# A change to a kernel

A Trainium2 kernel in raw Bass. Each change is traced through the code before it is run; then its result is given, and at the end why.

## The inputs

From the reference program:

~~~python
D_MODEL = 1024
BATCH = 1
SEQ = 512
DEPTH = 1
DEC_BATCH = 8
DEC_SEQ = 1
PAST_LEN = 4096
PAGE_SIZE = 128
MIX_WIDTH = D_MODEL
POOL_WIDTH = MIX_WIDTH // 2
POOL_GROUPS = 4
POOL_GROUP_DIM = POOL_WIDTH // POOL_GROUPS
POOL_WINDOWS = (2, 4, 8, 16)
POOL_BUF = max(POOL_WINDOWS) - 1
MLSTM_WIDTH = MIX_WIDTH - POOL_WIDTH
MLSTM_HEADS = 4
MLSTM_HEAD_DIM = MLSTM_WIDTH // MLSTM_HEADS
MLSTM_CHUNK = 64
N_MEM = 256
CA_HEADS = 4
CA_HEAD_DIM = D_MODEL // CA_HEADS
N_GROUPS = 4
EXPERTS_PER_GROUP = 4
N_EXPERTS = N_GROUPS * EXPERTS_PER_GROUP
TOP_K = 2
D_EXPERT = D_MODEL // 4
ALPHA = (2 * DEPTH) ** 0.25
BETA = (8 * DEPTH) ** -0.25
LN_EPS = 1e-5
GATE_OFF = POOL_WIDTH + 4 * MLSTM_WIDTH
IN_COLS = GATE_OFF + 2 * MLSTM_HEADS
kernel_name = "hymba_pool_mlstm_memxattn_hmoe_step"
F32 = jnp.float32
~~~

The reference program's inputs, by name, type and shape:

~~~text
x_prompt: float32 [1, 512, 1024]
x_sample: float32 [8, 1, 1024]
mem_prompt: float32 [1, 256, 1024]
cache_pool: float32 [1, 8, 15, 512]
state_mlstm_C: float32 [1, 8, 4, 128, 128]
state_mlstm_n: float32 [1, 8, 4, 128]
state_mlstm_m: float32 [1, 8, 4]
cache_mem_k: float32 [1, 8, 256, 4, 256]
cache_mem_v: float32 [1, 8, 256, 4, 256]
emb_ln_g: float32 [1024]
emb_ln_b: float32 [1024]
w_in: float32 [1, 1024, 2568]
b_i: float32 [1, 4]
b_f: float32 [1, 4]
pool_w: float32 [1, 4, 128, 128]
pool_scale: float32 [1, 512]
mlstm_norm_g: float32 [1, 512]
w_out: float32 [1, 1024, 1024]
ln1_g: float32 [1, 1024]
ln1_b: float32 [1, 1024]
ca_wq: float32 [1, 1024, 1024]
ca_wk: float32 [1, 1024, 1024]
ca_wv: float32 [1, 1024, 1024]
ca_wo: float32 [1, 1024, 1024]
ln2_g: float32 [1, 1024]
ln2_b: float32 [1, 1024]
w_gr: float32 [1, 1024, 4]
b_gr: float32 [1, 4]
w_er: float32 [1, 1024, 16]
b_er: float32 [1, 16]
w_gate: float32 [1, 16, 1024, 256]
w_up: float32 [1, 16, 1024, 256]
w_down: float32 [1, 16, 256, 1024]
ln3_g: float32 [1, 1024]
ln3_b: float32 [1, 1024]
~~~

## The kernel

This version passes the check below. Parts that the changes do not touch are left out, as marked.

~~~python
import numpy as np
import concourse.bass as bass
from concourse import mybir
from contextlib import ExitStack
F32 = mybir.dt.float32
BF16 = mybir.dt.bfloat16
U32 = mybir.dt.uint32
I32 = mybir.dt.int32
ALU = mybir.AluOpType
ACT = mybir.ActivationFunctionType
AX = mybir.AxisListType.X
D = 1024
NP_, NS = 512, 8
NTOK = NP_ + NS
NT = 5
TR = NTOK // NT
LAST = NP_ - (NT - 1) * TR
KC = D // 128
H, HD = 4, 128
PW = 512
NPOOL = 15
NM = 256
CE = 256
NE, NG, EG = 16, 4, 4
DE = 256
C = 128
# ... lines 27 to 33 stand in the diff
GRP = [(0, 3 * TR), (3 * TR, 2 * TR)]
COLS = 316
PADC = 16
BIG = -3.0e38
def rows_of(t):
    return LAST if t == NT - 1 else TR
# ... lines 40 to 49 left out
def layer_kernel(nc, a, o):
    (o_xp, o_xs, o_ppool, o_pC, o_pn, o_pm, o_pmk, o_pmv, o_spool, o_sC, o_sn, o_sm) = o
    ctx = ExitStack()
    with ctx:
        def sb(name, shape, dt=F32):
            return ctx.enter_context(nc.sbuf_tensor(name, shape, dt))
        def sem(name):
            return ctx.enter_context(nc.semaphore(name))
# ... lines 58 to 62 left out
        x2_d = dram("x2_d", [NTOK, D])
        lst_d = dram("lst_d", [NE * R, LW], U32)
        acc_d = dram("acc_d", [NTOK + R, D])
        lst_e = lst_d.rearrange("(r e) w -> r e w", e=NE)
        xn = sb("xn", [128, NT, D])
        xT = sb("xT", [128, KC, NTOK])
        wring = sb("wring", [128, WR, KC, 512])
        con = sb("con", [128, COLS])
        gb = sb("gb", [128, 2, D])
# ... lines 72 to 91 left out
        ps = [ctx.enter_context(nc.psum_tensor(f"ps{i}", [128, 512], F32)) for i in range(8)]
        RING_A, RING_D, MBANK = ps[0:3], ps[3:6], ps[6:8]
        ident = con[:, 0:128]
# ... lines 95 to 119 left out
        kw = gb[:, 0, 0:640].rearrange("p (t k) -> p t k", t=NT)
        Cout = gb[:, 1, 0:512].rearrange("p (b k) -> p b k", b=2)
        kvr = view(0, 6144, "p (s m d) -> p s m d", s=3, m=2)
# ... lines 123 to 129 stand in the diff
        xturn = view(9376, NT * D, "p (t k q) -> p t k q", t=NT, k=KC)
        xg = view(6304, 3072, "p (s d) -> p s d", s=3)
        xgT = view(9376, 3072, "p (s k c) -> p s k c", s=3, k=KC)
# ... lines 133 to 139 left out
        ctxs = smp[:, 2048:2304]
        Es = poolw[0:32, 0:2, :].rearrange("p a b -> p (a b)")
        sS = poolw[:, 2, 0:64].rearrange("p (m r) -> p m r", m=2)
# ... lines 143 to 146 left out
        mx4 = sb("mx4", [128, 12])
# ... lines 148 to 150 left out
        dst = sb("dst", [TR, 2, NT], U32)
        tokg = smp[0:TR, 1024:1024 + 2 * LW * NT].rearrange("p (t k w) -> p t k w", t=NT, k=2)
# ... lines 153 to 160 left out
        act_full, act_free, dve_full, dve_free = sem("act_full"), sem("act_free"), sem("dve_full"), sem("dve_free")
        dve_step, act_step, pool_step = sem("dve_step"), sem("act_step"), sem("pool_step")
        mem_in = [sem(f"mem_in{m}") for m in range(2)]
        wk_in = [sem(f"wk_in{q}") for q in range(3)]
# ... lines 165 to 174 stand in the diff
        mb_full, wexp_done, sel_done = sem("mb_full"), sem("wexp_done"), sem("sel_done")
        c_out, un_out, sn_out = [sem(f"c_out{i}") for i in range(2)], sem("un_out"), sem("sn_out")
        sig_done = sem("sig_done")
# ... lines 178 to 183 left out
        hs_var, hs_rstd, hs_ready = sem("hs_var"), sem("hs_rstd"), sem("hs_ready")
        sq2_out, kq_done = sem("sq2_out"), sem("kq_done")
# ... lines 186 to 192 stand in the diff
        mask_ready, dst_ready, lst_zero, lst_out, idx_in = [sem(s) for s in ("mask_ready", "dst_ready", "lst_zero", "lst_out", "idx_in")]
        xg_in = [sem(f"xg_in{i}") for i in range(3)]
# ... lines 195 to 207 left out
        at, used = {}, {}
        def wcols(w, c0, n=512):
            return w[0].rearrange("(k p) c -> p k c", p=128)[:, :, c0:c0 + n]
        BLOCKS = [("wk0", wcols(a["ca_wk"], 0)), ("wk1", wcols(a["ca_wk"], 512)),
# ... lines 212 to 218 left out
        BI = {name: i for i, (name, _) in enumerate(BLOCKS)}
# ... lines 220 to 227 left out
        def add_windows(add, g, link):
            src = uT[:, g]
            for j in range(g + 1):
# ... lines 231 to 234 left out
                src = d
            return ins
        @block.tensor
        def _(pe):
            na, nd = [0], [0]
            def bank_a():
                k = na[0]
                na[0] += 1
                if k >= 3:
                    pe.wait_ge(act_free, k - 2)
                return RING_A[k % 3]
            def bank_d():
                k = nd[0]
                nd[0] += 1
                if k >= 3:
                    pe.wait_ge(dve_free, k - 2)
                return RING_D[k % 3]
# ... lines 252 to 270 left out
            for m in range(2):
                pe.wait_ge(mem_in[m], 16)
                for q in range(2):
# ... lines 274 to 276 left out
                    last.then_inc(act_full, 1)
            pe.wait_ge(act_free, 4)
            for name in ("wk0", "wk1", "wv0", "wv1"):
                w = wring[:, 0] if name == "wk0" else use_block(name)
                for m in range(2):
# ... lines 282 to 289 left out
                    last.then_inc(act_full, 1)
# ... lines 291 to 296 left out
            last.then_inc(dve_full, 1)
            pe.wait_ge(act_free, 8)
            for m in range(2):
                for q in range(2):
                    bk = bank_a()
                    for k in range(4):
                        last = nc.tensor.transpose(bk[:, k * 128:k * 128 + 128], mkn[:, m, (4 * q + k) * 128:(4 * q + k + 1) * 128], ident)
                    last.then_inc(act_full, 1)
            def transpose_x(t, ready):
                pe.wait_ge(ready, t + 1)
                for q in range(2):
                    bk = bank_a()
# ... lines 309 to 314 stand in the diff
            pe.wait_ge(wgr_in, 64)
            for c0, cn in GRP:
                bk = bank_a()
                contract(bk[0:36, 0:cn], lambda k: wg[:, k, :], lambda k: xT[:, k, c0:c0 + cn]).then_inc(act_full, 1)
            project("q", range(4))
            project("k", range(4))
            qk_groups = na[0]
            w = use_block("v")
            for t in range(NT):
                bk = bank_d()
                contract(bk[0:TR, :], lambda k: xT[:, k, t * TR:t * TR + TR], lambda k: w[:, k, :]).then_inc(dve_full, 1)
# ... lines 326 to 335 left out
            nc.tensor.transpose(bk[0:NS, 44:48], frow[:, NP_:NTOK], ident[0:4, 0:4]).then_inc(dve_full, 1)
            at["gcol"] = nd[0]
            pe.wait_ge(act_free, qk_groups)
            for src in (qT, kT):
# ... lines 340 to 342 left out
                last.then_inc(dve_full, 1)
# ... lines 344 to 347 left out
            last.then_inc(dve_full, 1)
# ... lines 349 to 351 left out
            def scores(h):
# ... lines 353 to 481 left out
            pe.wait_ge(act_free, na[0])
            project("wq0", range(4), groups=GRP[1:2])
            project("wq1", range(4), groups=GRP[1:2])
            pe.wait_ge(act_free, na[0])
            for q in range(2):
# ... lines 487 to 489 left out
                last.then_inc(act_full, 1)
            at["sample q"] = na[0]
            project("wq1", range(4), groups=GRP[0:1])
            pe.wait_ge(act_free, na[0])
            NQ = NT * 4
            def attend(n):
# ... lines 496 to 499 left out
                last.then_inc(act_full, 1)
                at["attend", n] = na[0]
            def transpose_probs(n):
                pe.wait_ge(prob_ready, n + 1)
# ... lines 504 to 506 left out
                last.then_inc(act_full, 1)
                at["probs", n] = na[0]
            def context(h, ec, group):
                c0, cn = group
                bk = bank_a()
                for m in range(2):
                    last = mm(bk[:, 0:cn], mv[:, m, h * CE + ec * 128:h * CE + ec * 128 + 128], paT[:, h, m, c0:c0 + cn], start=(m == 0), stop=(m == 1))
                last.then_inc(act_full, 1)
            for n in range(NQ):
                attend(n)
                if n >= 3:
                    transpose_probs(n - 3)
                if n >= 16:
# ... lines 520 to 542 stand in the diff
                for b in samples:
                    n = NS + b
                    pe.wait_ge(kv_in[n % 3], 16 * (n // 3 + 1))
                    for m in range(2):
                        for h in range(4):
                            last = mm(CTX[32 * h:32 * h + 32, 0:CE], paz[:, m, 4 * b + h, :], kvr[:, n % 3, m, h * CE:h * CE + CE],
                                      start=(b + m == 0), stop=(b == NS - 1 and m == 1))
# ... lines 550 to 560 stand in the diff
                at["router", t] = na[0]
            def router_rows(t):
                pe.wait_ge(act_free, at["router", t])
                bk = bank_d()
                nc.tensor.transpose(bk[0:TR, 0:20], lgT[:, t % 2, :], ident[0:20, 0:20]).then_inc(dve_full, 1)
                at["router rows", t] = nd[0]
            def count_choices(n):
                a0, a1 = ROUTED[n]
                pe.wait_ge(mask_ready, n + 1)
                bk = bank_d()
                for t in range(a0, a1 + (a1 == NT)):
                    for i in range(min(t + 1, NT)):
# ... lines 573 to 604 stand in the diff
            def turn_rows(e, s, k):
                if not (isinstance(e, int) and e == 0):
# ... lines 607 to 609 left out
                for q in range(2):
                    for j in range(4):
                        kk = 4 * q + j
                        last = nc.tensor.transpose(ps[q][:, j * C:j * C + C], xg[:, s, kk * 128:kk * 128 + 128], ident)
# ... lines 614 to 677 left out
        def _(sp):
            def block_load(i):
                if i >= WR:
                    sp.wait_ge(*used[i - WR])
                sp.dma_start(wring[:, i % WR], BLOCKS[i][1]).then_inc(blk_in[i % WR], 16)
            def kv_load(n):
                if n >= 3:
                    if n - 3 < NS:
                        sp.wait_ge(k_used, n - 2)
                    else:
                        sp.wait_ge(v_used, n - 3 - NS + 1)
                sp.dma_start(kvr[:, n % 3], kv_src[n].rearrange("(m p) h e -> p m (h e)", p=128)).then_inc(kv_in[n % 3], 16)
# ... lines 690 to 696 left out
            for q in range(4):
                sp.dma_start(wring[:, 0, 2 * q:2 * q + 2, :], BLOCKS[0][1][:, 2 * q:2 * q + 2, :]).then_inc(wk_in[q] if q < 3 else blk_in[0], 16)
            block_load(1)
            xp = a["x_prompt"][0]
            for t in range(NT):
                sp.dma_start(xn[0:rows_of(t), t, :], xp[t * TR:t * TR + rows_of(t), :]).then_inc(x_in, 16)
            sp.dma_start(xn[LAST:TR, NT - 1, :], a["x_sample"][:, 0, :]).then_inc(x_in, 16)
            sp.dma_start(gb[:, 0, :], a["emb_ln_g"].partition_broadcast(128)).then_inc(emb_in, 16)
            sp.dma_start(gb[:, 1, :], a["emb_ln_b"].partition_broadcast(128)).then_inc(emb_in, 16)
            block_load(2)
            sp.dma_start(cache, a["cache_pool"][0].rearrange("b r c -> (b r) c")).then_inc(cache_in, 16)
            for i in range(3, BI["wc0"] + 1):
                block_load(i)
# ... lines 710 to 716 stand in the diff
                    sp.wait_ge(kq_done, b - 3)
# ... lines 718 to 730 stand in the diff
                sp.wait_ge(*used[NB - WR + e])
                expert_load(e, e)
# ... lines 733 to 743 left out
            with sp.If(over > 0):
                sp.wait_ge(gu_full, NE)
                sp.wait_ge(lst_out, 16 * 2 * NT)
                sp.wait_ge(y_full, NE)
                with sp.Fori(0, NE) as e:
# ... lines 749 to 752 left out
                    for c in range(1, NCH):
# ... lines 754 to 757 left out
                        sp.dma_start(list1.bitcast(U32).unsqueeze(1), lst_e[c * C:c * C + C, bass.ds(e, 1), :]).then_inc(ov_idx, 16)
                sp.wait_ge(ov_go, NE * (NCH - 1) + 1)
            for s in range(3):
# ... lines 761 to 774 stand in the diff
            for i in range(2):
                sp.wait_ge(c_out[i], 64)
# ... lines 777 to 779 left out
            sp.wait_ge(sn_out, 16)
        @block.scalar
        def _(act):
            nf = [0]
            steps = [0]
            A = nc.scalar.activation
            def full():
                k = nf[0]
                nf[0] += 1
                act.wait_ge(act_full, k + 1)
                return RING_A[k % 3]
            def link(ins):
                steps[0] += 1
                ins.then_inc(act_step, 1)
                act.wait_ge(act_step, steps[0])
            act.dma_start(con[:, :], a["consts"]).then_inc(con_in, 16)
            for m in range(2):
                for q in range(2):
                    bk = full()
                    A(memT[:, 4 * q:4 * q + 4, m * 128:m * 128 + 128], bk[:, :].rearrange("p (k c) -> p k c", k=4), ACT.Copy).then_inc(act_free, 1)
            for name, dstn in (("k", mkn), ("v", mv)):
                for hf in range(2):
                    for m in range(2):
                        bk = full()
                        A(dstn[:, m, hf * 512:hf * 512 + 512], bk[:, :], ACT.Copy).then_inc(act_free, 1)
                        act.wait_ge(act_free, nf[0])
                        out = (o_pmk if name == "k" else o_pmv)[0, 0].rearrange("(m p) h e -> p m (h e)", p=128)
                        act.dma_start(out[:, m, hf * 512:hf * 512 + 512], dstn[:, m, hf * 512:hf * 512 + 512]).then_inc(mk_out if name == "k" else mv_out, 16)
            for m in range(2):
                for q in range(2):
                    bk = full()
                    A(mkT[:, 4 * q:4 * q + 4, m * 128:m * 128 + 128], bk[:, :].rearrange("p (k c) -> p k c", k=4), ACT.Copy).then_inc(act_free, 1)
            def take_x(t):
                for q in range(2):
                    bk = full()
                    A(xT[:, 4 * q:4 * q + 4, t * TR:t * TR + TR], bk[:, 0:4 * TR].rearrange("p (k c) -> p k c", k=4), ACT.Copy).then_inc(act_free, 1)
# ... lines 816 to 884 left out
            for g in range(4):
                for c0, cn in GRP:
                    bk = full()
                    A(mixT[:, g, c0:c0 + cn], bk[:, 0:cn], ACT.Copy, scale=colv[:, g:g + 1]).then_inc(act_free, 1)
# ... lines 889 to 897 left out
            for q in range(2):
                bk = full()
                A(qs2[:, q * 512:q * 512 + 512], bk[0:NS, :], ACT.Copy).then_inc(act_free, 1)
            take_queries(1, GRP[0:1])
            def take_context(h, ec, group, samples):
                c0, cn = group
                bk = full()
                cn -= samples
                A(ctxT[:, 2 * h + ec, c0:c0 + cn], bk[:, 0:cn], ACT.Copy).then_inc(act_free, 1)
            def take_probs(n):
# ... lines 908 to 932 stand in the diff
                    act.wait_ge(dve_full, at["router rows", t - 2])
                A(lgT[:, t % 2, :], bk[0:20, 0:TR], ACT.Identity, bias=colv[0:20, 10:11]).then_inc(act_free, 1)
            def route_exp(n):
                r = rt[:, ROUTED[n][0]:ROUTED[n][1], :]
# ... lines 937 to 951 stand in the diff
                A(xgT[:, s, 0:4, :], ps[0][:, :].rearrange("p (k c) -> p k c", k=4), ACT.Copy).then_inc(xgT_act, 1)
            def expert_exp(e, s):
# ... lines 954 to 956 left out
                A(sgm[:, 0, :], GU[s][:, 0:2 * C], ACT.Exp, scale=-1.0).then_inc(sgm_ready, 1)
            def expert_out(e, s, k):
# ... lines 959 to 962 left out
                A(ysb[:, s, 0:512], ps[4][:, :], ACT.Copy, scale=gate3[:, s:s + 1]).then_inc(y_act, 1)
# ... lines 964 to 966 left out
            for t in range(NT):
                A(xn[0:TR, t, :], xn[0:TR, t, :], ACT.Copy, scale=ALPHA).then_inc(xa_ready, 1)
                act.wait_ge(xa_ready, t + 1)
                act.dma_start(acc_d[t * TR:t * TR + TR, :], xn[0:TR, t, :]).then_inc(acc_out, 16)
# ... lines 971 to 1003 left out
        def _(dve):
            V = nc.vector
            nf = [0]
            steps = [0]
            def full():
                k = nf[0]
                nf[0] += 1
                dve.wait_ge(dve_full, k + 1)
                return RING_D[k % 3]
            def link(ins):
                steps[0] += 1
                ins.then_inc(dve_step, 1)
                dve.wait_ge(dve_step, steps[0])
# ... lines 1017 to 1056 left out
            for t in range(NT):
                bk = full()
                src = bk[0:TR, :].rearrange("p (h c) -> p h c", h=H)
# ... lines 1060 to 1203 left out
            head_norm2(3)
            carried(6)
            take_heads(3)
# ... lines 1207 to 1219 stand in the diff
                    dve.wait_ge(dve_free, nf[0])
                    if q == 0:
                        statistics(t, 0)
                norm(t, signal, first_known=True)
            dve.wait_ge(gb_in, 32)
            residual(0, x1_ready)
            carried(7)
            residual(1, x1_ready)
            bk = full()
            ck = P[0:NS, 10964:10964 + 512]
            link(V.tensor_tensor(v4(ck), v4(bk[0:NS, :]), b4(sg8[:, 16:20]), ALU.mult))
            V.tensor_tensor(vsn, vsn, ck, ALU.add).then_inc(dve_free, 1)
            dve.wait_ge(dve_free, nf[0])
# ... lines 1233 to 1245 left out
            residual(2, x1_ready)
            bk = full()
            for h in range(H):
                last = V.scalar_tensor_tensor(mixT[:, 4 + h, NP_:NTOK], bk[:, h * NS:h * NS + NS], colv[:, 4 + h:5 + h], sgT[:, h, NP_:NTOK], ALU.mult, ALU.mult)
            last.then_inc(dve_free, 1)
            residual(3, x1_ready)
            residual(4, x1_ready)
            NQ = NT * 4
# ... lines 1254 to 1267 stand in the diff
                V.tensor_reduce(mx4[0:TR, n % 4:n % 4 + 1], RING_A[k % 3][0:TR, 0:NM], AX, ALU.max, negate=True).then_inc(nmax_done, 1)
# ... lines 1269 to 1298 stand in the diff
                r, T = rt[:, a0:a1, :], a1 - a0
                one = {name: r[:, :, 88 + i:89 + i] for i, name in enumerate(("gmax", "m1", "m2", "acc", "pg", "xx"))}
                return r, T, one
            def choose(n):
                r, T, one = routing(n)
                gmax, m1, m2, acc = one["gmax"], one["m1"], one["m2"], one["acc"]
                g, e16, gx, og, o1, o2, ein = [r[:, :, lo:hi] for lo, hi in ((0, 4), (4, 20), (20, 24), (24, 28), (28, 32), (32, 36), (36, 40))]
                O1, O2, tmp = [r[:, :, lo:lo + 16].rearrange("p t (g j) -> p t g j", g=NG) for lo in (40, 56, 72)]
                sc4 = lambda x: x.broadcast_to([TR, T, 4])
                by_group = lambda x: x.unsqueeze(3).broadcast_to([TR, T, NG, EG])
                by_expert = lambda x: x.unsqueeze(2).broadcast_to([TR, T, NG, EG])
                rank = con[0:TR, 312:316].unsqueeze(1).broadcast_to([TR, T, 4])
                def first_of(x):
                    link(V.tensor_tensor(x, x, rank, ALU.mult))
                    link(V.tensor_reduce(acc, x, AX, ALU.max))
                    link(V.tensor_tensor(x, x, sc4(acc), ALU.is_equal))
                link(V.tensor_reduce(gmax, g, AX, ALU.max))
                V.tensor_tensor(gx, g, sc4(gmax), ALU.subtract).then_inc(rt_dve, 1)
                link(V.tensor_tensor(og, g, sc4(gmax), ALU.is_equal))
                first_of(og)
                link(V.tensor_tensor(tmp, e16.rearrange("p t (g j) -> p t g j", g=NG), by_group(og), ALU.mult))
                link(V.tensor_reduce(ein, tmp.rearrange("p t g j -> p t j g"), AX, ALU.add))
                link(V.tensor_reduce(m1, ein, AX, ALU.max))
                link(V.tensor_tensor(o1, ein, sc4(m1), ALU.is_equal))
                first_of(o1)
                link(V.scalar_tensor_tensor(ein, o1, BIG, ein, ALU.mult, ALU.add))
                link(V.tensor_reduce(m2, ein, AX, ALU.max))
                V.tensor_tensor(one["xx"], m2, m1, ALU.subtract).then_inc(rt_dve, 1)
                link(V.tensor_tensor(o2, ein, sc4(m2), ALU.is_equal))
                first_of(o2)
                V.tensor_tensor(O1, by_group(og), by_expert(o1), ALU.mult)
                link(V.tensor_tensor(O2, by_group(og), by_expert(o2), ALU.mult))
                a0, a1 = ROUTED[n]
                V.tensor_tensor(Mb16[:, a0:a1, :], r[:, :, 40:56], r[:, :, 56:72], ALU.add).then_inc(mask_ready, 1)
            def gates(n):
                r, T, one = routing(n)
                pg, xx = one["pg"], one["xx"]
                g1, g2 = [tokg[:, ROUTED[n][0]:ROUTED[n][1], k, 1:2] for k in range(2)]
                dve.wait_ge(rt_act, 2 * n + 2)
                link(V.tensor_reduce(pg, r[:, :, 20:24], AX, ALU.add))
                link(V.scalar_tensor_tensor(pg, xx, 1.0, pg, ALU.add, ALU.mult))
                link(V.reciprocal(g1, pg))
                link(V.tensor_tensor(g2, g1, xx, ALU.mult))
            def list_rows(n):
                a0, a1 = ROUTED[n]
                r, T, one = routing(n)
                bk = full()
                base = con[0:TR, 296:312].unsqueeze(1).broadcast_to([TR, T, NE])
                tmp = r[:, :, 72:88]
                last = V.scalar_tensor_tensor(tmp, bk[0:TR, a0 * NE:a1 * NE].rearrange("p (t e) -> p t e", t=T), float(NE), base, ALU.mult, ALU.add)
                if a1 == NT:
                    last = V.tensor_reduce(most[0:1, :], bk[0:1, NT * NE:(NT + 1) * NE], AX, ALU.max)
                last.then_inc(dve_free, 1)
                dve.wait_ge(dve_free, nf[0])
                both = r[:, :, 40:72].rearrange("p t (k e) -> p t k e", k=2)
                link(V.tensor_tensor(both, both, tmp.unsqueeze(2).broadcast_to([TR, T, 2, NE]), ALU.mult))
# ... lines 1355 to 1376 stand in the diff
            def expert_in(e, s):
                dve.wait_ge(xgT_full, e * 2 + 2)
                V.tensor_copy(xgT[:, s, 4:8, :], ps[1][:, :].rearrange("p (k c) -> p k c", k=4)).then_inc(xgT_dve, 1)
            def expert_hidden(e, s):
                dve.wait_ge(sgm_ready, e + 1)
                x = sgm[:, 0, :]
                V.tensor_scalar(x, x, 1.0, None, ALU.add).then_inc(hsteps, 1)
                dve.wait_ge(hsteps, e * 3 + 1)
                V.reciprocal(x, x).then_inc(hsteps, 1)
# ... lines 1386 to 1389 left out
            def expert_out(e, s, k):
# ... lines 1391 to 1394 left out
                V.tensor_scalar(ysb[:, s, 512:D], ps[5][:, :], gate3[:, s:s + 1], None, ALU.mult).then_inc(y_dve, 1)
# ... lines 1396 to 1450 left out
        def _(pool):
            G = nc.gpsimd
            steps = [0]
            def link(ins):
                steps[0] += 1
                ins.then_inc(pool_step, 1)
                pool.wait_ge(pool_step, steps[0])
# ... lines 1458 to 1472 left out
            def norm_rstd():
                x = rstd[0:TR, pows[0] % NT:pows[0] % NT + 1]
                pows[0] += 1
                pool.wait_ge(var_ready, pows[0])
                link(G.tensor_scalar(x, agg[0:TR, 1:2], LN_EPS, None, ALU.add))
                G.tensor_tensor(x, x, half[0:TR, 0:1], ALU.pow).then_inc(rstd_ready, 1)
# ... lines 1479 to 1569 left out
            def norm_vectors(gname, bname):
                pool.dma_start(gb[:, 0, :], a[gname][0].partition_broadcast(128)).then_inc(gb_in, 16)
                pool.dma_start(gb[:, 1, :], a[bname][0].partition_broadcast(128)).then_inc(gb_in, 16)
# ... lines 1573 to 1580 left out
            norm_rstd()
            update_state(7)
            norm_rstd()
            head_rstd(4, NS, H)
            for t in range(3):
# ... lines 1586 to 1591 stand in the diff
                pool.wait_ge(kv_in[b % 3], 16 * (b // 3 + 1))
                pool.wait_ge(qb_in[b % 4], 16 * (b // 4 + 1))
                x = kvr[:, b % 3]
                G.tensor_tensor(x, x, qb[:, b % 4:b % 4 + 1].broadcast_to([128, 2, D]), ALU.mult).then_inc(kq_done, 1)
# ... lines 1596 to 1616 stand in the diff
            pool.wait_ge(x2_out, 16 * NT)
            def gather(e):
# ... lines 1619 to 1621 left out
                pool.indirect_dma_start(out=xg[:, s, :], out_offset=None, in_=x2_d,
                                        in_offset=bass.IndirectOffsetOnAxis(ap=lists[:, e, 0:1].bitcast(U32), axis=0)).then_inc(xg_in[s], 16)
            def set_gate(e):
# ... lines 1625 to 1627 left out
                G.tensor_copy(gate3[:, e % 3:e % 3 + 1], lists[:, e, 1:2]).then_inc(gate_set, 1)
            def scatter(e):
# ... lines 1630 to 1635 left out
                pool.indirect_dma_start(out=acc_d, out_offset=bass.IndirectOffsetOnAxis(ap=lists[:, e, 2:3].bitcast(U32), axis=0),
                                        in_=ysb[:, e % 3, :], in_offset=None, compute_op=ALU.add).then_inc(y_out[e % 3], 16)
# ... lines 1638 to 1643 stand in the diff
                scatter_of = e - 5
                if scatter_of >= 0:
# ... lines 1646 to 1652 left out
            with pool.If(over > 0):
                pool.wait_ge(xgT_full, 2 * NE)
                pool.wait_ge(y_out[(NE - 1) % 3], 16 * ((NE - 1) // 3 + 1))
                def step(i, done):
                    G.tensor_tensor(turn[:, i:i + 1], turn[:, 3:4], turn[:, 3:4], ALU.mult).then_inc(done, 1)
                step(0, ov_turn)
                step(1, ov_back)
                step(2, ov_go)
                with pool.Fori(0, NE * (NCH - 1)) as n:
                    pool.wait_ge(ov_idx, n * 16 + 16)
                    step(0, ov_turn)
                    pool.indirect_dma_start(out=xg[:, 0, :], out_offset=None, in_=x2_d,
                                            in_offset=bass.IndirectOffsetOnAxis(ap=list1[:, 0:1].bitcast(U32), axis=0)).then_inc(ov_x, 16)
                    pool.wait_ge(ov_yc, n + 1)
                    step(1, ov_back)
                    pool.indirect_dma_start(out=acc_d, out_offset=bass.IndirectOffsetOnAxis(ap=list1[:, 2:3].bitcast(U32), axis=0),
# ... lines 1669 to 1678 stand in the diff
    import concourse.bacc as bacc
    from concourse.bass_utils import run_bass_kernel_spmd
# ... lines 1681 to 1686 left out
    outs = [nc.dram_tensor(f"out_{i}", shape, F32, kind="ExternalOutput").ap() for i, shape in enumerate(_OUTS)]
# ... lines 1688 to 1690 left out
~~~

## The check

Each version is built for the chip and then run in the instruction-level simulator with its race detector on. The run must end, and the outputs must be finite and agree with the reference within bounds. A version can fail by a data race, a semaphore race, a deadlock, NaN or inf, wrong values, a read of memory that it has not written, or a refusal by the build. The simulator fills memory that was never written with NaN and refuses most reads of bytes that still belong to an earlier tile.

## Change 1, to the kernel above

~~~diff
--- before.py
+++ after.py
@@ -27,7 +27,7 @@
 NCH = -(-NTOK // C)
 R = NCH * C
 WR = 3
-ROUTED = [(0, 3), (3, 4), (4, NT)]
+ROUTED = [(0, 2), (2, 3), (3, 4), (4, NT)]
 LW = 3
 ALPHA = 2.0 ** 0.25
 LN_EPS = 1e-5
@@ -123,7 +123,7 @@
         qcT = view(6304, 4160, "p (k c) -> p k c", k=KC)
         paT = view(10464, 4160, "p (h m c) -> p h m c", h=4, m=2)
         Er = view(14830, 1024, "p (s m) -> p s m", s=4)
-        qb = wring[:, 2].rearrange("p k c -> p (k c)").rearrange("p (s d) -> p s d", d=D)
+        qb = xT.rearrange("p k c -> p (k c)")[:, 0:4 * D].rearrange("p (s d) -> p s d", d=D)
         paz = view(14830, 2048, "p (m r c) -> p m r c", m=2, r=32)
         ctxT = mixT
         dnr = view(0, 6144, "p (s f d) -> p s f d", s=3, f=2)
@@ -165,10 +165,10 @@
         con_in, x_in, gb_in, small_in, cache_in = [sem(s) for s in ("con_in", "x_in", "gb_in", "small_in", "cache_in")]
         wgr_in, st_in, emb_in = sem("wgr_in"), sem("st_in"), sem("emb_in")
         blk_in = [sem(f"blk_in{i}") for i in range(WR)]
-        x0_ready, x1_ready, x2_ready, x3_ready = sem("x0_ready"), sem("x1_ready"), sem("x2_ready"), sem("x3_ready")
+        x0_ready, x1_ready, x2_ready, rows_out = sem("x0_ready"), sem("x1_ready"), sem("x2_ready"), sem("rows_out")
         x3_centred, x3_scaled, x4_ready, x_out = sem("x3_centred"), sem("x3_scaled"), sem("x4_ready"), sem("x_out")
         var_ready, rstd_ready = sem("var_ready"), sem("rstd_ready")
-        out_done = sem("out_done")
+        out_done, beta_out = sem("out_done"), sem("beta_out")
         mk_out, mv_out = sem("mk_out"), sem("mv_out")
         memset_done = sem("memset_done")
         rows_act, rows_dve = sem("rows_act"), sem("rows_dve")
@@ -186,7 +186,7 @@
         qb_in = [sem(f"qb_in{i}") for i in range(4)]
         kv_in = [sem(f"kv_in{i}") for i in range(3)]
         k_used, v_used = sem("k_used"), sem("v_used")
-        nmax_done, prob_ready = sem("nmax_done"), sem("prob_ready")
+        nmax_done, inv_done, prob_ready = sem("nmax_done"), sem("inv_done"), sem("prob_ready")
         s_nmax, s_exp, s_prob, paz_zero = sem("s_nmax"), sem("s_exp"), sem("s_prob"), sem("paz_zero")
         x2_out, x2_turned, ctx_copied = sem("x2_out"), sem("x2_turned"), sem("ctx_copied")
         rt_act, rt_dve = sem("rt_act"), sem("rt_dve")
@@ -309,6 +309,7 @@
                     for k in range(4):
                         last = nc.tensor.transpose(bk[:, k * TR:k * TR + TR], xn[0:TR, t, (4 * q + k) * 128:(4 * q + k + 1) * 128], ident[0:TR, 0:TR])
                     last.then_inc(act_full, 1)
+                at["x2 rows", t] = na[0]
             for t in range(NT):
                 transpose_x(t, x0_ready)
             pe.wait_ge(act_free, na[0])
@@ -520,23 +521,27 @@
                     pe.wait_ge(act_free, at["probs", 11])
                     for g in (2 * (n - 16), 2 * (n - 16) + 1):
                         context(g // 2, g % 2, GRP[0])
+            contexts_early = na[0]
             for n in range(NQ - 3, NQ):
                 transpose_probs(n)
-            pe.wait_ge(k_used, NS)
-            bk = bank_d()
-            for m in range(2):
-                last = nc.tensor.transpose(bk[0:32, m * 128:m * 128 + 128], sS[:, m, :], ident)
-            last.then_inc(dve_full, 1)
-            at["sample scores"] = nd[0]
             pe.wait_ge(act_free, at["probs", NQ - 1])
             for g in range(8):
                 context(g // 2, g % 2, GRP[1])
-            pe.wait_ge(s_prob, 1)
-            bk = bank_d()
-            for m in range(2):
-                last = nc.tensor.transpose(bk[:, m * 32:m * 32 + 32], Es[:, m * 128:m * 128 + 128], ident[0:32, 0:32])
-            last.then_inc(dve_full, 1)
-            at["sample probs"] = nd[0]
+            contexts_late = na[0]
+            def transpose_sample_scores():
+                pe.wait_ge(k_used, NS)
+                bk = bank_d()
+                for m in range(2):
+                    last = nc.tensor.transpose(bk[0:32, m * 128:m * 128 + 128], sS[:, m, :], ident)
+                last.then_inc(dve_full, 1)
+                at["sample scores"] = nd[0]
+            def transpose_sample_probs():
+                pe.wait_ge(s_prob, 1)
+                bk = bank_d()
+                for m in range(2):
+                    last = nc.tensor.transpose(bk[:, m * 32:m * 32 + 32], Es[:, m * 128:m * 128 + 128], ident[0:32, 0:32])
+                last.then_inc(dve_full, 1)
+                at["sample probs"] = nd[0]
             CTX = MBANK[0]
             def sample_context(samples):
                 pe.wait_ge(dve_free, at["sample probs"])
@@ -550,11 +555,11 @@
                     last.then_inc(v_used, 1)
             def transpose_context():
                 pe.wait_ge(ctx_copied, 1)
-                bk = bank_d()
+                bk = bank_a()
                 for ec in range(2):
                     last = nc.tensor.transpose(bk[:, ec * 256:ec * 256 + 128], ctxs[:, ec * 128:ec * 128 + 128], ident)
-                last.then_inc(dve_full, 1)
-                at["sample context"] = nd[0]
+                last.then_inc(act_full, 1)
+                at["sample context"] = na[0]
             def router(t):
                 bk = bank_a()
                 contract(bk[0:20, 0:TR], lambda k: wr[:, k, :], lambda k: xT[:, k, t * TR:t * TR + TR]).then_inc(act_full, 1)
@@ -573,32 +578,39 @@
                         last = mm(bk[0:TR, t * NE:t * NE + NE], (trib if i == t else onesb)[:, :], Mb16[:, i, :],
                                   start=(i == 0), stop=(i == min(t, NT - 1)))
                 last.then_inc(dve_full, 1)
-            pe.wait_ge(act_free, na[0])
+            pe.wait_ge(act_free, contexts_early)
             WC = ("wc0", "wc1")
             for t in range(NT):
+                if t == 2:
+                    pe.wait_ge(act_free, contexts_late)
                 if t == NT - 1:
-                    pe.wait_ge(dve_free, at["sample context"])
+                    pe.wait_ge(act_free, at["sample context"])
                 rows_project(t, WC[0:1], ctxT)
                 if t >= 2:
                     router_rows(t - 2)
+                if t == 1:
+                    transpose_sample_probs()
                 if t >= 1:
                     transpose_x(t - 1, x2_ready)
                 rows_project(t, WC[1:2], ctxT)
+                if t == 0:
+                    transpose_sample_scores()
+                if 1 <= t < NT - 1:
+                    sample_context(((0, 1, 2), (3, 4, 5), (6, 7))[t - 1])
                 if t >= 1:
-                    pe.wait_ge(act_free, na[0])
+                    pe.wait_ge(act_free, at["x2 rows", t - 1])
                     router(t - 1)
-                if t < 3:
-                    sample_context(((0, 1, 2), (3, 4, 5), (6, 7))[t])
-                if t == 2:
+                if t == NT - 2:
+                    count_choices(0)
                     transpose_context()
-            count_choices(0)
+            count_choices(1)
             router_rows(NT - 2)
             transpose_x(NT - 1, x2_ready)
             pe.wait_ge(act_free, na[0])
             router(NT - 1)
-            count_choices(1)
+            count_choices(2)
             router_rows(NT - 1)
-            count_choices(2)
+            count_choices(3)
             pe.wait_ge(dve_free, nd[0])
             GU = [ps[2], ps[3], ps[6]]
             YB = [ps[4], ps[5]]
@@ -710,7 +722,8 @@
             sp.wait_ge(act_full, at["pool"])
             for n in range(3):
                 kv_load(n)
-            sp.wait_ge(*used[BI["wq0"]])
+            block_load(BI["wc1"])
+            sp.wait_ge(*used[BI["wq1"]])
             sp.wait_ge(sq2_out, 16)
             for b in range(NS):
                 if b >= 4:
@@ -718,13 +731,13 @@
                 sp.dma_start(qb[:, b % 4], sq2_d[b].partition_broadcast(128)).then_inc(qb_in[b % 4], 16)
                 if b >= 2:
                     kv_load(b + 1)
-            sp.wait_ge(kq_done, NS)
-            block_load(BI["wc1"])
+            kv_load(NS + 1)
+            kv_load(NS + 2)
             sp.wait_ge(*used[NB - WR])
             expert_load(0, 0)
-            for n in range(NS + 1, 2 * NS):
+            for n in range(NS + 3, 2 * NS):
                 kv_load(n)
-            sp.wait_ge(dve_full, at["sample context"])
+            sp.wait_ge(v_used, NS)
             for e in range(3):
                 down_load(e, e)
             for e in (1, 2):
@@ -761,14 +774,11 @@
                 sp.wait_ge(y_out[s], 16 * (6 if s == 0 else 5))
             for t in range(NT):
                 sp.dma_start(xn[0:TR, t, :], acc_d[t * TR:t * TR + TR, :]).then_inc(x3_in[t], 16)
-            for t in range(NT):
-                if t < NT - 1:
-                    sp.wait_ge(x3_ready, t + 1)
-                else:
-                    sp.wait_ge(x4_ready, 1)
-                sp.dma_start(o_xp[0, t * TR:t * TR + rows_of(t), :], xn[0:rows_of(t), t, :]).then_inc(x_out, 16)
+            sp.wait_ge(x4_ready, 1)
+            sp.dma_start(o_xp[0, (NT - 1) * TR:NP_, :], xn[0:LAST, NT - 1, :]).then_inc(x_out, 16)
             sp.dma_start(o_xs.rearrange("b one d -> (b one) d"), xn[LAST:TR, NT - 1, :]).then_inc(x_out, 16)
-            sp.wait_ge(x_out, 16 * (NT + 1))
+            sp.wait_ge(x_out, 32)
+            sp.wait_ge(rows_out, 16 * (NT - 1))
             sp.wait_ge(out_done, 16 * 2)
             for i in range(2):
                 sp.wait_ge(c_store[i], 16 * BUF.count(i))
@@ -908,25 +918,30 @@
                 t, h = divmod(n, 4)
                 bk = full()
                 A(paT[:, h, :, t * TR:t * TR + TR], bk[:, 0:2 * TR].rearrange("p (m c) -> p m c", m=2), ACT.Copy).then_inc(act_free, 1)
+            def scale_probs(n):
+                act.wait_ge(inv_done, n + 1)
+                s = n % 4
+                A(Er[0:TR, s, :], Er[0:TR, s, :], ACT.Copy, scale=mx4[0:TR, 8 + s:9 + s]).then_inc(prob_ready, 1)
             NQ = NT * 4
             act.wait_ge(c_store[1], 16 * BUF.count(1))
             for n in range(NQ):
                 bk = full()
                 act.wait_ge(nmax_done, n + 1)
                 A(Er[0:TR, n % 4, :], bk[0:TR, 0:NM], ACT.Exp, bias=mx4[0:TR, n % 4:n % 4 + 1], accum_out=mx4[0:TR, 4 + n % 4:5 + n % 4]).then_inc(act_free, 1)
+                if n >= 1:
+                    scale_probs(n - 1)
                 if n >= 3:
                     take_probs(n - 3)
                 if n >= 16:
                     for g in (2 * (n - 16), 2 * (n - 16) + 1):
                         take_context(g // 2, g % 2, GRP[0], 0)
+            scale_probs(NQ - 1)
             for n in range(NQ - 3, NQ):
                 take_probs(n)
-            for g in range(4):
+            for g in range(8):
                 take_context(g // 2, g % 2, GRP[1], NS)
             act.wait_ge(s_nmax, 1)
             A(Es, RING_D[(at["sample scores"] - 1) % 3][0:32, 0:NM], ACT.Exp, bias=mx4[0:32, 0:1], accum_out=mx4[0:32, 4:5]).then_inc(s_exp, 1)
-            for g in range(4, 8):
-                take_context(g // 2, g % 2, GRP[1], NS)
             def take_router(t):
                 bk = full()
                 if t >= 2:
@@ -937,15 +952,40 @@
                 for i, x in enumerate((r[:, :, 20:24], r[:, :, 93:94])):
                     act.wait_ge(rt_dve, 2 * n + i + 1)
                     A(x, x, ACT.Exp).then_inc(rt_act, 1)
-            for t in range(NT):
-                if t == NT - 1:
-                    route_exp(0)
-                take_x(t)
+            def take_sample_context():
+                bk = full()
+                assert nf[0] == at["sample context"]
+                for ec in range(2):
+                    src = bk[:, ec * 256:ec * 256 + 132].rearrange("p (h r) -> p h r", h=4)[:, :, 0:32:4]
+                    last = A(ctxT.rearrange("p (h e) c -> p h e c", e=2)[:, :, ec, NP_:NTOK], src, ACT.Copy)
+                last.then_inc(act_free, 1)
+            def turn_x(t):
                 act.wait_ge(x2_ready, t + 1)
                 A(xturn[0:TR, t], xn[0:TR, t, :].rearrange("p (q k) -> p k q", k=KC), ACT.Copy).then_inc(x2_turned, 1)
-                take_router(t)
-            route_exp(1)
+                act.wait_ge(x2_turned, t + 1)
+                act.dma_start(x2_d[t * TR:t * TR + TR, :], xturn[0:TR, t].rearrange("p k q -> p (k q)")).then_inc(x2_out, 16)
+            act.wait_ge(kq_done, NS)
+            for t in range(NT):
+                take_x(t)
+                if t < NT - 1:
+                    turn_x(t)
+                if t == NT - 3:
+                    act.wait_ge(v_used, NS)
+                    act.wait_ge(sn_out, 16)
+                    A(ctxs, MBANK[0][:, 0:CE], ACT.Copy).then_inc(ctx_copied, 1)
+                if t == NT - 2:
+                    take_router(t)
+                    route_exp(1)
+                elif t == NT - 1:
+                    take_router(t)
+                    turn_x(t)
+                else:
+                    take_router(t)
+                if t == NT - 3:
+                    take_sample_context()
+                    route_exp(0)
             route_exp(2)
+            route_exp(3)
             GU = [ps[2], ps[3], ps[6]]
             def expert_in(e, s):
                 act.wait_ge(xgT_full, e * 2 + 1)
@@ -1207,13 +1247,11 @@
             def take_logits(t):
                 bk = full()
                 V.tensor_copy(rt[:, t, 0:20], bk[0:TR, 0:20]).then_inc(dve_free, 1)
-            def residual(t, signal, logits=False):
+            def residual(t, signal, between=()):
                 for q in range(2):
-                    if q == 1 and logits:
-                        take_logits(t - 2)
-                        if t == NT - 1:
-                            dve.wait_ge(dve_free, nf[0])
-                            choose(0)
+                    if q == 1:
+                        for step in between:
+                            step()
                     bk = full()
                     x = xn[0:TR, t, q * 512:q * 512 + 512]
                     V.scalar_tensor_tensor(x, x, ALPHA, bk[0:TR, :], ALU.mult, ALU.add).then_inc(dve_free, 1)
@@ -1254,14 +1292,11 @@
             def finish_probs(n):
                 dve.wait_ge(act_free, at["attend", n])
                 s = n % 4
-                link(V.reciprocal(mx4[0:TR, 8 + s:9 + s], mx4[0:TR, 4 + s:5 + s]))
-                V.tensor_scalar(Er[0:TR, s, :], Er[0:TR, s, :], mx4[0:TR, 8 + s:9 + s], None, ALU.mult).then_inc(prob_ready, 1)
+                V.reciprocal(mx4[0:TR, 8 + s:9 + s], mx4[0:TR, 4 + s:5 + s]).then_inc(inv_done, 1)
             def sample_scores(b):
                 dve.wait_ge(kq_done, b + 1)
                 V.tensor_reduce(sS[:, :, 4 * b:4 * b + 4], kvr[:, b % 3].rearrange("p m (h e) -> p m h e", h=4), AX, ALU.add).then_inc(k_used, 1)
-            sample_scores(0)
-            sample_scores(1)
-            later = (2, 5, 8, 11, 14, 17)
+            later = (8, 10, 12, 14, 16, 18)
             for n in range(NQ):
                 k = at["attend", n] - 1
                 dve.wait_ge(act_full, k + 1)
@@ -1269,30 +1304,24 @@
                 if n >= 1:
                     finish_probs(n - 1)
                 if n in later:
-                    sample_scores(2 + later.index(n))
+                    sample_scores(later.index(n))
             finish_probs(NQ - 1)
-            bk = full()
-            assert nf[0] == at["sample scores"]
-            V.tensor_reduce(mx4[0:32, 0:1], bk[0:32, 0:NM], AX, ALU.max, negate=True).then_inc(s_nmax, 1)
-            dve.wait_ge(s_exp, 1)
-            V.reciprocal(mx4[0:32, 8:9], mx4[0:32, 4:5]).then_inc(dve_free, 1)
-            dve.wait_ge(dve_free, nf[0])
-            V.tensor_scalar(Es, Es, mx4[0:32, 8:9], None, ALU.mult).then_inc(s_prob, 1)
-            bk = full()
-            dve.wait_ge(paz_zero, 1)
-            for m in range(2):
-                diag = paz[:, m].rearrange("p r c -> p (r c)")[:, 0:32 * 32:33]
-                last = V.tensor_copy(diag, bk[:, m * 32:m * 32 + 32])
-            last.then_inc(dve_free, 1)
-            def take_sample_context():
-                dve.wait_ge(v_used, NS)
-                dve.wait_ge(sn_out, 16)
-                V.tensor_copy(ctxs, MBANK[0][:, 0:CE]).then_inc(ctx_copied, 1)
+            sample_scores(NS - 2)
+            sample_scores(NS - 1)
+            def sample_softmax():
                 bk = full()
-                assert nf[0] == at["sample context"]
-                for ec in range(2):
-                    src = bk[:, ec * 256:ec * 256 + 132].rearrange("p (h r) -> p h r", h=4)[:, :, 0:32:4]
-                    last = V.tensor_copy(ctxT.rearrange("p (h e) c -> p h e c", e=2)[:, :, ec, NP_:NTOK], src)
+                assert nf[0] == at["sample scores"]
+                V.tensor_reduce(mx4[0:32, 0:1], bk[0:32, 0:NM], AX, ALU.max, negate=True).then_inc(s_nmax, 1)
+                dve.wait_ge(s_exp, 1)
+                V.reciprocal(mx4[0:32, 8:9], mx4[0:32, 4:5]).then_inc(dve_free, 1)
+                dve.wait_ge(dve_free, nf[0])
+                V.tensor_scalar(Es, Es, mx4[0:32, 8:9], None, ALU.mult).then_inc(s_prob, 1)
+            def take_sample_probs():
+                bk = full()
+                dve.wait_ge(paz_zero, 1)
+                for m in range(2):
+                    diag = paz[:, m].rearrange("p r c -> p (r c)")[:, 0:32 * 32:33]
+                    last = V.tensor_copy(diag, bk[:, m * 32:m * 32 + 32])
                 last.then_inc(dve_free, 1)
             def routing(n):
                 a0, a1 = ROUTED[n]
@@ -1355,22 +1384,27 @@
                 link(V.tensor_reduce(r[:, :, 89:91], both, AX, ALU.add))
                 V.tensor_copy(dst[:, :, a0:a1], r[:, :, 89:91].rearrange("p t k -> p k t")).then_inc(dst_ready, 1)
             dve.wait_ge(gb_in, 64)
-            for t in range(NT):
-                if t == 3:
-                    take_sample_context()
-                residual(t, x2_ready, logits=t >= 2)
+            def choose_now(n):
+                dve.wait_ge(dve_free, nf[0])
+                choose(n)
+            residual(0, x2_ready)
+            sample_softmax()
+            residual(1, x2_ready, between=(take_sample_probs,))
+            residual(2, x2_ready, between=(lambda: take_logits(0),))
+            residual(3, x2_ready, between=(lambda: take_logits(1), lambda: choose_now(0)))
             gates(0)
             list_rows(0)
-            take_logits(NT - 2)
-            dve.wait_ge(dve_free, nf[0])
-            choose(1)
+            residual(4, x2_ready, between=(lambda: take_logits(2), lambda: choose_now(1)))
             gates(1)
             list_rows(1)
-            take_logits(NT - 1)
-            dve.wait_ge(dve_free, nf[0])
-            choose(2)
+            take_logits(NT - 2)
+            choose_now(2)
             gates(2)
             list_rows(2)
+            take_logits(NT - 1)
+            choose_now(3)
+            gates(3)
+            list_rows(3)
             link(V.tensor_scalar(most[:, :], most[:, :], float(C), None, ALU.is_gt))
             V.tensor_copy(flag[0:1, 0:1], most[:, :]).then_inc(flag_ready, 1)
             GU = [ps[2], ps[3], ps[6]]
@@ -1586,6 +1620,7 @@
                 norm_rstd()
             pool.wait_ge(x1_ready, NT)
             norm_vectors("ln2_g", "ln2_b")
+            pool.dma_start(o_xp[0, 0:(NT - 1) * TR, :], a["ln3_b"][0].partition_broadcast((NT - 1) * TR)).then_inc(beta_out, 16)
             pool.wait_ge(act_free, at["sample q"])
             pool.dma_start(sq2_d, qs2).then_inc(sq2_out, 16)
             for b in range(NS):
@@ -1596,21 +1631,21 @@
             pool.wait_ge(sq2_out, 16)
             pool.wait_ge(act_free, at["probs", 4 * NT - 1])
             G.memset(paz, 0.0).then_inc(paz_zero, 1)
-            for t in range(NT):
-                norm_rstd()
-                pool.wait_ge(x2_turned, t + 1)
-                pool.dma_start(x2_d[t * TR:t * TR + TR, :], xturn[0:TR, t].rearrange("p k q -> p (k q)")).then_inc(x2_out, 16)
-            norm_vectors("ln3_g", "ln3_b")
             for w in (0, 2):
                 G.iota(tokg[:, :, :, w].bitcast(I32), pattern=[[TR, NT], [0, 2]], base=0, channel_multiplier=1).then_inc(tok_ready, 1)
             pool.wait_ge(tok_ready, 2)
-            for t in range(NT):
-                for n, (a0, a1) in enumerate(ROUTED):
-                    if t == a0:
-                        pool.wait_ge(dst_ready, n + 1)
-                for k in range(2):
-                    pool.indirect_dma_start(out=lst_d, out_offset=bass.IndirectOffsetOnAxis(ap=dst[:, k, t:t + 1], axis=0),
-                                            in_=tokg[:, t, k, :].bitcast(U32), in_offset=None).then_inc(lst_out, 16)
+            def scatter_lists(n):
+                pool.wait_ge(dst_ready, n + 1)
+                for t in range(*ROUTED[n]):
+                    for k in range(2):
+                        pool.indirect_dma_start(out=lst_d, out_offset=bass.IndirectOffsetOnAxis(ap=dst[:, k, t:t + 1], axis=0),
+                                                in_=tokg[:, t, k, :].bitcast(U32), in_offset=None).then_inc(lst_out, 16)
+            for t in range(NT - 1):
+                norm_rstd()
+            scatter_lists(0)
+            norm_rstd()
+            for n in range(1, len(ROUTED)):
+                scatter_lists(n)
             pool.wait_ge(lst_out, 16 * 2 * NT)
             pool.dma_start(lists.bitcast(U32), lst_e[0:C, :, :]).then_inc(idx_in, 16)
             pool.wait_ge(idx_in, 16)
@@ -1638,6 +1673,7 @@
             for e in range(3):
                 gather(e)
                 set_gate(e)
+            norm_vectors("ln3_g", "ln3_b")
             for e in range(3, NE + 2):
                 if e < NE:
                     gather(e)
@@ -1669,10 +1705,10 @@
                                             in_=ysb[:, 0, :], in_offset=None, compute_op=ALU.add).then_inc(ov_out, 16)
                     pool.wait_ge(ov_out, n * 16 + 16)
                     step(2, ov_go)
+            pool.wait_ge(beta_out, 16)
             for t in range(NT - 1):
                 pool.wait_ge(x3_scaled, t + 1)
-                x = xn[0:TR, t, :]
-                G.tensor_tensor(x, x, gb[0:TR, 1, :], ALU.add).then_inc(x3_ready, 1)
+                pool.dma_start(o_xp[0, t * TR:t * TR + TR, :], xn[0:TR, t, :], accum_op=ALU.add).then_inc(rows_out, 16)
 _OUTS = [(1, 512, 1024), (8, 1, 1024), (1, 1, 15, 512), (1, 1, 4, 128, 128), (1, 1, 4, 128), (1, 1, 4),
          (1, 1, 256, 4, 256), (1, 1, 256, 4, 256), (1, 8, 15, 512), (1, 8, 4, 128, 128), (1, 8, 4, 128), (1, 8, 4)]
 def kernel(**inputs):
~~~

### Trace

1. Inventory, in diff order.
 - ROUTED: 4 ranges, (0,2),(2,3),(3,4),(4,5).
 - qb: moves from wring slot 2 to the first 4096 of xT's 4160 columns.
 - Semaphores: x3_ready goes; rows_out, beta_out, inv_done are new.
 - PE: records at["x2 rows"]; sample-score and sample-prob transposes move into the t loop; transpose_context uses ring A; contexts_early and contexts_late waits; count_choices runs four times.
 - SP: wc1 loads earlier, qb waits used[wq1], kv loads 9 and 10 are earlier, down_load waits v_used, and the output stores shrink.
 - ACT: scale_probs, all 8 late contexts before the Es exp, sample context copies, and the x2_d stores.
 - DVE: residual takes `between`; sample_scores are later; four choose/gates/list_rows.
 - Pool: beta DMA into o_xp, iota earlier, scatter_lists, ln3 vectors later, accumulating output DMA.

2. qb in xT. Can a load overwrite xT while a projection reads it? SP runs `sp.wait_ge(*used[BI["wq1"]])` first. The last PE reader of the old xT is `project("wq1", range(4), groups=GRP[0:1])`. The definition of `used` is left out, but expert_load(0,0) relies on the same entry for the block's weights. The next xT writer is take_x(0), behind `act.wait_ge(kq_done, NS)`, after all eight Pool multiplies. Slot reuse: b=4 waits kq_done 1, and b=7 waits kq_done 4. The range 0:4096 fits in 4160. Closed at both ends.

3. wring. block_load(wc1) waits for the block three earlier, wq0, whose slot was the old qb slot. Nothing else writes that slot between wq0 and wc1 now.

4. kv ring. kv_load(3) waits k_used 1, which DVE gives at n=8; kv_load(8) waits 6; kv_load(9) waits 7; kv_load(10) waits 8, given after the attention loop; kv_load(11) waits v_used 1. DVE's sample_scores(5) at n=18 needs kq_done 6, so kv 5 (after k_used 3) and qb 5 (after kq_done 2). No wait points forward. down_load writes dnr over kvr after v_used 8, when every PE read of kvr is complete.

5. Attention on ACT. Does scale_probs(n) read Er before Exp(n) landed? DVE's reciprocal waits `act_free` at attend n and then increments inv_done; ACT waits n+1. That crosses a semaphore, so the same-engine hazard closes. Trip n=1: ACT exp(1), scale_probs(0) waits inv_done 1; DVE after reduce(1) runs finish_probs(0), whose wait is already met by exp(0). Trip n=3: PE transposes probs 0 after prob_ready 1. Slot reuse at n=4: ACT took probs 0 in trip 3, so PE had read Er slot 0 and scale_probs(0) was complete. mx4 column 8 is rewritten only after act_free of attend 4. Last: scale_probs(19) precedes take_probs 17..19, and finish_probs(19) needs only exp(19).

6. Ring D order. PE: wc0(0), wc1(0), scores, wc0(1), probs, wc1(1), wc0(2), rows0, wc1(2), wc0(3), rows1, wc1(3), count0, wc0(4), rows2, wc1(4), count1, rows3, count2, rows4, count3. DVE: residual0 two, softmax, residual1 q0, probs, q1, residual2 q0, logits0, q1, residual3 q0, logits1, q1, list0, residual4 q0, logits2, q1, list1, logits3, list2, logits4, list3. They match. ACT's Es read of the scores bank is released by DVE only after s_exp.

7. Ring A order. PE: tx0, router0, tx1, router1, tx2, router2, context, tx3, router3, tx4, router4. ACT: take_x and take_router for 0, 1, 2, then take_sample_context, then 3, 4. Same order, and the assert on "sample context" falls after router2.

8. Cycles at t=3. PE's count_choices(0) waits mask_ready 1, from choose(0) inside residual(3), with logits 0 and 1 present. PE then needs ctx_copied; ACT's copy waits v_used 8, issued by sample_context((6,7)) before router(2). ACT next takes router2, the context and route_exp(0); only then does DVE pass gates(0) with rt_act 2, list_rows(0) and dst_ready. Pool sits in scatter_lists(0) before its fifth norm_rstd, which residual(4) needs; DVE issues list_rows(0) before residual(4). No cycle. Last trip: gates(3) needs rt_act 8 from route_exp(3), fed by choose(3), which needs logits 4 only.

9. Early projection. rows_project for t=0..2 reads columns 0..311, GRP[0], covered by contexts_early. t=3 starts at 312 and contexts_late was awaited at t=2. t=4 adds the sample columns after act_free of "sample context". take_context writes only 200 of 208 columns, leaving these eight.

10. xturn (9376..14495) overlaps paT (10464..14623). turn_x(0) waits x2_ready 1, whose residual consumed matmuls issued after all GRP[1] contexts. The Trainium skill's TensorE page states that matmuls start and complete in program order, so paT is no longer read. The x2_d store waits x2_turned; the gathers wait x2_out 80. xgT writes follow those gathers.

11. CTX bank. Its ACT read waits v_used 8; later ps[6] writes follow PE's wait for ctx_copied. ACT reading PSUM and copying a strided fp32 source is legal.

12. gb. The ln3 load follows `pool.wait_ge(x2_out, 16 * NT)`; each x2_out follows x2_ready, so DVE's ln2 reads are finished. The gb_in total of 96 is unchanged.

13. tokg iota now precedes x2. It writes words 0 and 2, DVE gates write word 1. Other tenants of smp columns 1024..1053 are left out. Printed waits before it cover x1_ready NT and sq2_out, but not sn_out or un_out; no printed line puts those buffers there.

14. Output. The beta DMA fills o_xp rows 0..415 and Pool waits beta_out 16 before accumulating. The DMA page of the Trainium skill allows accumulation only from GpSimd and warns that an accumulate beside another access loses data; beta_out gives the needed wait and the four targets are disjoint. SP stores rows 416..511, 96 rows, separately, and waits rows_out 64. Each tile is gated by x3_scaled, as the removed add was. The keyword is `accum_op`, where the indirect form uses `compute_op`; the plain form's signature is not printed.

15. Weighing. No ordering gap or cycle follows from printed lines. Residual risk sits in smp's hidden layout, hidden users of x3_ready and the accumulate keyword. The riskiest new access is qb over xT, closed by used[wq1] before and kq_done 8 after. The forecast is a pass.

Verdict before the run: it passes the check (chance of passing: 75 in 100).

### Result

The version passed the check. It also gave the right result on a Trainium2 chip.

## Why change 1 passed

A near version failed with a semaphore race:

~~~text
SemaphoreRace: SP (I-2817) increments semaphore 130:x_out from 64 to 80 and is not ordered after Pool (I-5483)'s wait for it >= 64, which can be met by Pool (I-5462) (incremented it to 16), Pool (I-5464) (incremented it to 32), Pool (I-5466) (incremented it to 48), Pool (I-5468) (incremented it to 64) and also by Pool (I-5464) (incremented it to 32), Pool (I-5466) (incremented it to 48), Pool (I-5468) (incremented it to 64) and this update: on hardware the wait may pass after either.
~~~

From that version to this one:

~~~diff
--- before.py
+++ after.py
@@ -166,5 +166,5 @@
         wgr_in, st_in, emb_in = sem("wgr_in"), sem("st_in"), sem("emb_in")
         blk_in = [sem(f"blk_in{i}") for i in range(WR)]
-        x0_ready, x1_ready, x2_ready, x3_ready = sem("x0_ready"), sem("x1_ready"), sem("x2_ready"), sem("x3_ready")
+        x0_ready, x1_ready, x2_ready, rows_out = sem("x0_ready"), sem("x1_ready"), sem("x2_ready"), sem("rows_out")
         x3_centred, x3_scaled, x4_ready, x_out = sem("x3_centred"), sem("x3_scaled"), sem("x4_ready"), sem("x_out")
         var_ready, rstd_ready = sem("var_ready"), sem("rstd_ready")
@@ -778,5 +778,6 @@
             sp.dma_start(o_xp[0, (NT - 1) * TR:NP_, :], xn[0:LAST, NT - 1, :]).then_inc(x_out, 16)
             sp.dma_start(o_xs.rearrange("b one d -> (b one) d"), xn[LAST:TR, NT - 1, :]).then_inc(x_out, 16)
-            sp.wait_ge(x_out, 16 * (NT + 1))
+            sp.wait_ge(x_out, 32)
+            sp.wait_ge(rows_out, 16 * (NT - 1))
             sp.wait_ge(out_done, 16 * 2)
             for i in range(2):
@@ -956,5 +957,5 @@
                 assert nf[0] == at["sample context"]
                 for ec in range(2):
-                    src = bk[:, ec * 256:ec * 256 + 128].rearrange("p (h r) -> p h r", h=4)[:, :, 0:32:4]
+                    src = bk[:, ec * 256:ec * 256 + 132].rearrange("p (h r) -> p h r", h=4)[:, :, 0:32:4]
                     last = A(ctxT.rearrange("p (h e) c -> p h e c", e=2)[:, :, ec, NP_:NTOK], src, ACT.Copy)
                 last.then_inc(act_free, 1)
@@ -1708,5 +1709,5 @@
             for t in range(NT - 1):
                 pool.wait_ge(x3_scaled, t + 1)
-                pool.dma_start(o_xp[0, t * TR:t * TR + TR, :], xn[0:TR, t, :], accum_op=ALU.add).then_inc(x_out, 16)
+                pool.dma_start(o_xp[0, t * TR:t * TR + TR, :], xn[0:TR, t, :], accum_op=ALU.add).then_inc(rows_out, 16)
 _OUTS = [(1, 512, 1024), (8, 1, 1024), (1, 1, 15, 512), (1, 1, 4, 128, 128), (1, 1, 4, 128), (1, 1, 4),
          (1, 1, 256, 4, 256), (1, 1, 256, 4, 256), (1, 8, 15, 512), (1, 8, 4, 128, 128), (1, 8, 4, 128), (1, 8, 4)]
~~~

The place most easily broken is completion counting for the output stores, now issued from two queues. Pool issues four accumulating DMAs and SP two plain ones. In this version `.then_inc(rows_out, 16)` is Pool's alone, reaching 64. `x_out` is SP's alone, reaching 32. SP's `sp.wait_ge(x_out, 32)` and `sp.wait_ge(rows_out, 16 * (NT - 1))` each need every increment of their semaphore.

The near version put all six on `x_out`. Its message names Pool (I-5483)'s wait for >= 64. Four Pool updates meet it, but so do three Pool updates plus SP (I-2817)'s. Nothing orders SP's update after that wait, or after all four Pool updates, so passing it does not prove that Pool's four stores landed. SP's own wait there, `16 * (NT + 1)` = 96, needed all six and is not blamed. No printed Pool line waits on `x_out`; that wait is likely added by the builder. The rule comes from the message. The Trainium skill's DMA page supports it: DMAs sharing one semaphore can fill each other's count.

The other risks close too. `pool.wait_ge(beta_out, 16)` precedes the accumulates. `qb` over `xT` lies between `used[wq1]` and `kq_done` 8. The near version's 128-wide view, with row pitch 32 instead of 33, would pick rows 32h+4b, which are not the rows of head h for h > 0; its run reports only the race, so it does not show this.

The trace in hindsight. Step 14 came nearest. It counted `rows_out` 64, the beta wait and the disjoint rows, but never asked whether Pool and SP share a semaphore, which is the near version's fault. Steps 2 to 11 close the buffer reuse and the cycles, with counts that recompute. Step 2 rested on the left-out definition of `used`, step 3 on the left-out block order, and step 13 on the hidden layout of `smp`. Step 8 did not trace `route_exp(1)`; it closes, since `choose_now(1)` needs logits 2 and the DVE work before it, and none of that waits for `route_exp(1)`. Step 11 passed the strided source without checking its pitch of 33, which picks columns 33h+4b. The result settles the doubts over `accum_op` being accepted, `x3_ready` having no hidden user, and the iota's columns in the check and on that chip run.

To carry over. When a change moves some output DMAs to another issuing queue, list who increments each completion semaphore, and check that no other queue's unordered increment can fill a wait's count.
